# A change to a kernel

A Trainium2 kernel in raw Bass. Each change is traced through the code before it is run; then its result is given, and at the end why.

## The inputs

From the reference program:

~~~python
D_MODEL = 1024
BATCH = 1
SEQ = 256
DEPTH = 2
N_A = DEPTH // 2
N_B = DEPTH - N_A
N_EVEN = (DEPTH + 1) // 2
N_ODD = DEPTH // 2
SSM_GROUP = 16
N_GROUPS = D_MODEL // SSM_GROUP
SSM_STATE = 64
SSM_CHUNK = 128
DT_MIN = 1e-3
DT_MAX = 1e-1
N_HEADS = 8
HEAD_DIM = D_MODEL // N_HEADS
MOBA_BLOCK = 256
MOBA_TOPK = 3
QUERY_CHUNK = 16
ROPE_THETA = 500000.0
ROT_DIM = HEAD_DIM // 4
D_FF_DENSE = 2816
N_EXPERTS = 8
MOE_TOPK = 2
D_FF_EXPERT = 3584
MOE_ROWS = 256
NORM_EPS = 1e-6
NEG_INF = -1e30
kernel_name = "yoco_s5_moba_moe_hybrid"
_drawn_inputs = setup_inputs
def setup_inputs(seed: int = 0) -> dict:
    key = jax.random.key(seed)
    ks = jax.random.split(key, 24)
    f32 = jnp.float32
    D, G, P, Q = D_MODEL, N_GROUPS, SSM_STATE, SSM_GROUP
    HD = N_HEADS * HEAD_DIM
    nrm = lambda k, shape, s: jax.random.normal(k, shape, f32) * s
    x = jax.random.normal(ks[0], (BATCH, SEQ, D), f32)
    offset = jax.random.randint(ks[1], (BATCH, 1), 0, 4096, dtype=jnp.int32)
    positions = offset + jnp.arange(SEQ, dtype=jnp.int32)[None, :]
    norms = 1.0 + nrm(ks[2], (DEPTH, 4, D), 0.02)
    s5_lam_re = -0.5 + nrm(ks[3], (N_A, G, P), 0.01)
    s5_lam_im = math.pi * jnp.arange(P, dtype=f32)[None, None, :] + nrm(ks[4], (N_A, G, P), 0.01)
    s5_log_dt = jax.random.uniform(ks[5], (N_A, G), f32, math.log(DT_MIN), math.log(DT_MAX))
    s5_b_re = nrm(ks[6], (N_A, G, P, Q), (2 * Q) ** -0.5)
    s5_b_im = nrm(ks[7], (N_A, G, P, Q), (2 * Q) ** -0.5)
    s5_c_re = nrm(ks[8], (N_A, G, Q, P), 0.5)
    s5_c_im = nrm(ks[9], (N_A, G, Q, P), 0.5)
    s5_d = nrm(ks[10], (N_A, D), 0.5)
    s5_w_glu = nrm(ks[11], (N_A, D, 2 * D), D ** -0.5)
    kv_norm = 1.0 + nrm(ks[12], (D,), 0.02)
    w_kv = nrm(ks[13], (D, 2 * HD), D ** -0.5)
    w_q = nrm(ks[14], (N_B, D, HD), D ** -0.5)
    w_o = nrm(ks[15], (N_B, HD, D), HD ** -0.5)
    ffn_w1 = nrm(ks[16], (N_EVEN, D, D_FF_DENSE), D ** -0.5)
    ffn_w3 = nrm(ks[17], (N_EVEN, D, D_FF_DENSE), D ** -0.5)
    ffn_w2 = nrm(ks[18], (N_EVEN, D_FF_DENSE, D), D_FF_DENSE ** -0.5)
    moe_router = nrm(ks[19], (N_ODD, D, N_EXPERTS), D ** -0.5)
    moe_bias = nrm(ks[20], (N_ODD, N_EXPERTS), 0.01)
    moe_w1 = nrm(ks[21], (N_ODD, N_EXPERTS, D, D_FF_EXPERT), D ** -0.5)
    moe_w3 = nrm(ks[22], (N_ODD, N_EXPERTS, D, D_FF_EXPERT), D ** -0.5)
    moe_w2 = nrm(ks[23], (N_ODD, N_EXPERTS, D_FF_EXPERT, D), D_FF_EXPERT ** -0.5)
    return {"x": x, "positions": positions, "norms": norms,
            "s5_lam_re": s5_lam_re, "s5_lam_im": s5_lam_im, "s5_log_dt": s5_log_dt,
            "s5_b_re": s5_b_re, "s5_b_im": s5_b_im, "s5_c_re": s5_c_re, "s5_c_im": s5_c_im,
            "s5_d": s5_d, "s5_w_glu": s5_w_glu,
            "kv_norm": kv_norm, "w_kv": w_kv, "w_q": w_q, "w_o": w_o,
            "ffn_w1": ffn_w1, "ffn_w3": ffn_w3, "ffn_w2": ffn_w2,
            "moe_router": moe_router, "moe_bias": moe_bias,
            "moe_w1": moe_w1, "moe_w3": moe_w3, "moe_w2": moe_w2}
def setup_inputs(seed=0):
    import zlib
    import numpy as np
    out = dict(_drawn_inputs(seed))
    spreads = {}
    factors = {}
    for name, (base, spread) in spreads.items():
        noise = np.random.default_rng([zlib.crc32(name.encode()), seed]).standard_normal(out[name].shape)
        drawn = base * np.exp(spread * noise) if base else spread * noise
        out[name] = __import__('jax').numpy.asarray(drawn.astype(out[name].dtype))
    for name, factor in factors.items():
        out[name] = (out[name] * factor).astype(out[name].dtype)
    return out
~~~

## The kernel

This version passes the check below. Parts that the changes do not touch are left out, as marked.

~~~python
from contextlib import ExitStack
import numpy as np
import concourse.bass as bass
from concourse import mybir
F32 = mybir.dt.float32
F32R = mybir.dt.float32r
I32 = mybir.dt.int32
ALU = mybir.AluOpType
ACT = mybir.ActivationFunctionType
AX_X = mybir.AxisListType.X
P = 128
D = 1024
S = 256
NT = S // P
KT = D // P
G, NSTATE, CH = 64, 64, 16
STEP = 8
NC = S // STEP
GB = 8
NB = G // GB
GQ = G // 4
HEADS, DH, ROT = 8, 128, 32
HALF = ROT // 2
FD = 2816
E, FE = 8, 3584
BK = 512
# ... lines 27 to 49 left out
SPLIT = 3
# ... lines 51 to 68 left out
FFN_ORDER = swiglu_pieces(FULL + 1, True)
ORDER = swiglu_pieces(UNITS, False)
GLU0 = 0
FFN0 = GLU0 + len(GLU_ORDER)
KV0 = FFN0 + len(FFN_ORDER)
# ... lines 74 to 83 left out
        self.eng, self.sem, self.n, self.extra = eng, sem, 0, 0
# ... lines 85 to 99 left out
def trunk(nc, a, out, until="all"):
    ctx = ExitStack()
    with ctx:
        def sb(name, shape, dt=F32):
            return ctx.enter_context(nc.sbuf_tensor(name, shape, dt))
        sems = {}
        def sem(name):
            if name not in sems:
                sems[name] = ctx.enter_context(nc.semaphore(name))
            return sems[name]
        x = sb("x", [P, NT, D])
        xn = sb("xn", [P, NT, D])
# ... lines 112 to 115 left out
        tri = sb("tri", [P, P])
        ones = sb("ones", [P, P])
# ... lines 118 to 120 left out
        gcol = sb("gcol", [P, 8, KT])
        kvcol = sb("kvcol", [P, KT])
# ... lines 123 to 128 stand in the diff
        rt = sb("rt", [P, 9, NT, E])
        rs = sb("rs", [P, 8, NT])
        slot = sb("slot", [P, NT, E + 1])
        wgt = sb("wgt", [P, NT, E + 1])
        count = sb("count", [P, E + 1], I32)
        posi = sb("posi", [P, NT], I32)
        posf = sb("posf", [P, NT])
        freq = sb("freq", [P, HALF])
        rope_sin = sb("rope_sin", [P, NT * HALF])
        rope_cos = sb("rope_cos", [P, NT * HALF])
        rope_tmp = sb("rope_tmp", [P, NT * HALF])
        small = sb("small", [P, 14, G])
        with nc.sbuf_tensor("s5_ring", [P, 28672], F32) as ring, nc.sbuf_tensor("s5_work", [P, 15900], F32) as work:
# ... lines 142 to 149 left out
        mix_at = sb("mix", [P, NT * D])
        late = sb("late", [P, 7900])
        ps = ctx.enter_context(nc.psum_tensor("ps", [P, 8, BK], F32))
# ... lines 153 to 161 left out
        mix = view(mix_at, 0, NT, D)
# ... lines 163 to 184 left out
        ytile = view(work, 10304, STEP, GQ, CH)
        xT = [t[:].rearrange("p (k s) -> p k s", s=S) for t in (xT_hi, xT_lo)]
        hidT = [hidT_hi, hidT_lo]
        tmpT = view(late, 2048, KT, S)
# ... lines 189 to 204 left out
        def bcast_last(ap, n):
            return ap.rearrange("p (k o) -> p k o", o=1).broadcast_to([P, ap.shape[1], n])
        def bcast_mid(ap, n):
            return ap.rearrange("p (o k) -> p o k", o=1).broadcast_to([P, n, ap.shape[1]])
# ... lines 209 to 226 left out
        class Splitter:
            def __init__(self, make, at, end):
                self.make, self.at, self.end = make, at, end
            def upto(self, n):
                for k in range(self.at, min(n, self.end)):
                    self.make(k, 0)
                self.at = max(self.at, min(n, self.end))
# ... lines 234 to 237 left out
        ffn, attn, moe = stop >= 1, stop >= 2, stop >= 3
        END = [FFN0, KV0, MOE0, MOE0 + SPLIT][stop]
        block = ctx.enter_context(nc.Block())
        @block.sync
        def _(sp):
# ... lines 243 to 249 left out
            sp.dma_start(posi[:], a["positions"]).then_inc(sem("pos_in"), 16)
# ... lines 251 to 254 left out
            sp.dma_start(gcol[:], a["norm_cols"]).then_inc(sem("const_in"), 16)
            sp.dma_start(kvcol[:], a["kv_norm"]).then_inc(sem("const_in"), 16)
            sp.dma_start(wr[:], a["moe_router"]).then_inc(sem("const_in"), 16)
            sp.dma_start(rbias[:], a["moe_bias"].broadcast_to([P, E])).then_inc(sem("const_in"), 16)
            for t in range(NT):
                sp.wait_ge(sem("h_ready"), t + 1)
                sp.dma_start(vtok[t * NC // NT:(t + 1) * NC // NT], xn[:, t, :]).then_inc(sem("v_in"), 16)
            sp.wait_ge(sem("toep_zero"), 1)
            for half in range(2):
                sp.wait_ge(sem("taps_ready"), NB // 2 * (half + 1))
                gs = slice(half * (G // 2), (half + 1) * (G // 2))
                for m in range(STEP):
                    sp.dma_start(toep[CH * m:CH * (m + 1), gs, CH * m:P],
                                 taps[half][0:CH, :, 0:P - CH * m]).then_inc(sem("toep_in"), 16)
            def load(n, src, down=False, cols=BK):
# ... lines 270 to 272 left out
                sp.dma_start(dst[:, :, 0:cols] if cols < BK else dst, src).then_inc(landed[n % RING], 16)
# ... lines 274 to 282 left out
            sp.wait_ge(sem("toep_in"), 16 * 2 * STEP)
# ... lines 284 to 288 left out
            sp.wait_ge(sem("y_copied"), 1)
            for t in range(NT):
                for q in range(4):
                    rows = slice(q * NC + t * NC // NT, q * NC + (t + 1) * NC // NT)
                    sp.dma_start(mix[:, t, q * D // 4:(q + 1) * D // 4],
                                 ytile[rows].rearrange("c l g i -> c l (g i)")).then_inc(sem(f"y_in_{t}"), 16)
# ... lines 295 to 312 left out
            if moe:
                with sp.Fori(0, E) as i:
                    for c, (kind, j, k) in enumerate(ORDER):
                        n = MOE0 + c
                        w = a[f"moe_{kind}"][0, bass.ds(i, 1)]
                        if kind == "w2":
                            at = j * BK + k * 2 * P
                            src = w[:, at:at + 2 * P, :]
                        else:
                            src = w[:, 4 * k * P:4 * (k + 1) * P, j * BK:(j + 1) * BK]
                        sp.wait_ge(sem("low_ready"), i * PER_EXPERT + n - RING + 1)
                        sp.dma_start(piece(raw[:, n % RING, :], n, kind == "w2"),
                                     src.rearrange("o (k p) n -> p (o k) n", p=P)).then_inc(landed[n % RING], 16)
# ... lines 326 to 329 left out
        def _(pool):
            chain = Chain(pool, sem("pool_chain"))
            nc.gpsimd.memset(const[:, 0:1], EPS).then_inc(sem("eps_set"), 1)
            nc.gpsimd.memset(const[:, 1:2], HALF_PI).then_inc(sem("eps_set"), 1)
            nc.gpsimd.memset(const[:, 2:3], 0.0).then_inc(sem("eps_set"), 1)
# ... lines 335 to 340 left out
            for k in range(HALF):
                nc.gpsimd.memset(freq[:, k:k + 1], INV_FREQ[k]).then_inc(sem("iotas"), 1)
# ... lines 343 to 351 left out
            nc.gpsimd.memset(ones[:], 1.0).then_inc(sem("masks_ready"), 1)
# ... lines 353 to 358 left out
            pool.wait_ge(sem("iotas"), 3 + HALF)
# ... lines 360 to 387 left out
        def _(act):
            chain = Chain(act, sem("act_chain"))
            squared = [0]
            def squares(rows, ready=None):
                for t in range(NT):
                    if ready:
                        act.wait_ge(sem(ready), t + 1)
                    nc.scalar.activation(xn[:, t, :], rows[t], ACT.Square, accum_out=ss[:, t:t + 1])\
                        .then_inc(sem("squared"), 1)
                squared[0] += NT
            def root():
# ... lines 399 to 404 stand in the diff
                if n in TAIL_PIECES:
                    act.wait_ge(sem("ffn_tail"), 32)
                if n >= SPLIT:
                    act.wait_ge(sem("used"), i * PER_EXPERT + n - SPLIT + 1)
                nc.scalar.activation(high[:, n % SPLIT, :], raw[:, n % RING, :], ACT.Copy)\
                    .then_inc(sem("high_ready"), 1)
            pieces = Splitter(make_high, 0, END)
# ... lines 412 to 417 left out
            def high_of(src, dst, ready):
                nc.scalar.activation(dst, src, ACT.Copy).then_inc(sem(ready), 1)
# ... lines 420 to 452 left out
            def trig(src, sin, cos, tmp, unit, ready, done):
                act.wait_ge(sem(ready), 1)
                chain(nc.scalar.activation(tmp, src, ACT.Abs))
# ... lines 456 to 462 stand in the diff
                .then_inc(sem("v_grouped"), 1)
            act.wait_ge(sem("v_grouped"), 1)
            nc.scalar.activation(toep, const[:, 2:3].rearrange("p (g m) -> p g m", g=1).broadcast_to([P, G, P]),
# ... lines 466 to 480 left out
            for b in range(NB):
# ... lines 482 to 485 left out
                act.wait_ge(sem("taps_made"), b + 1)
                half, at = b // (NB // 2), (b % (NB // 2)) * GB
# ... lines 488 to 497 stand in the diff
            for n in range(NT):
                pieces.upto(4 * n + 3 + SPLIT)
                used(4 * n + 3)
                for t in range(NT):
                    if n >= 1:
# ... lines 503 to 508 stand in the diff
            if ffn:
                squares(x_rows, "added_0")
                high_of_xT("ffn")
                root()
# ... lines 513 to 518 stand in the diff
            if attn:
                squares(x_rows, "added_1")
                def heads(t, bank, dst, name):
                    nc.scalar.activation(dst, ps[:, bank, :], ACT.Copy, scale=rstd[:, t:t + 1])\
# ... lines 523 to 536 left out
                for b in range(4):
                    act.wait_ge(sem("k_transposed"), b + 1)
# ... lines 539 to 545 left out
                for b in range(4):
                    act.wait_ge(sem("q_transposed"), b + 1)
# ... lines 548 to 550 left out
                for h in range(HEADS + 3):
# ... lines 552 to 564 left out
                    if 2 <= h < HEADS + 2:
                        k = h - 2
                        act.wait_ge(sem("prob_transposed"), k + 1)
                        if k >= 2:
                            act.wait_ge(sem("o_made"), k - 1)
# ... lines 570 to 575 stand in the diff
                root()
                pieces.upto(MOE0 + SPLIT)
            if moe:
                squares(x_rows, "added_2")
# ... lines 580 to 587 left out
                def hidden(i, blocks):
# ... lines 589 to 593 left out
                    for half in range(2):
# ... lines 595 to 598 left out
                        for b in range(blocks):
                            last = nc.scalar.activation(y_rows[:, b, half * BK:(half + 1) * BK],
                                                        ps[:, 4 + 2 * b + half, :], ACT.Copy)
                        last.then_inc(sem("y_rows"), 1)
# ... lines 603 to 606 left out
                act.wait_ge(sem("routed"), 1)
                for b in range(BLOCKS):
                    by_blocks(act, 0, high_of_expert(b))
                with act.Fori(0, E) as i:
                    act.wait_ge(sem("weighted_T"), i + 1)
                    nc.scalar.activation(weightedT, ps[:, 3, :].rearrange("p (t s) -> p t s", t=BLOCKS), ACT.Copy)\
# ... lines 613 to 618 stand in the diff
        @block.vector
        def _(dve):
            chain = Chain(dve, sem("dve_chain"))
            rooted = [0]
            TT, TS, STT = nc.vector.tensor_tensor, nc.vector.tensor_scalar, nc.vector.scalar_tensor_tensor
# ... lines 624 to 627 left out
            def reduce_angle(v, tmp):
                chain(TS(tmp, v, INV_2PI, ROUND, ALU.mult, ALU.add))
                chain(TS(tmp, tmp, -ROUND, None, ALU.add))
                chain(STT(out=v, in0=tmp, scalar=-TWO_PI_HI, in1=v, op0=ALU.mult, op1=ALU.add))
                chain(STT(out=v, in0=tmp, scalar=-TWO_PI_LO, in1=v, op0=ALU.mult, op1=ALU.add))
                return TS(v, v, PI_BELOW, -PI_BELOW, ALU.min, ALU.max)
# ... lines 634 to 645 left out
            dve.wait_ge(sem("iotas"), 3 + HALF)
            chain(TT(zr, lr, dt, ALU.mult))
            chain(TT(zi, li, dt, ALU.mult))
            chain(TS(m8, zr, float(STEP), None, ALU.mult))
            TT(mag, bcast_mid(zr, NPOW), bcast_last(powers[:], G), ALU.mult).then_inc(sem("mag_in"), 1)
            chain(reduce_angle(zi, tmp))
            chain(TS(zi, zi, INV_2PI, None, ALU.mult))
            chain(TT(ang, bcast_mid(zi, NPOW), bcast_last(powers[:], G), ALU.mult))
# ... lines 654 to 664 stand in the diff
            chain(TT(sinn, sinn, mag, ALU.mult))
            re, im = slice(0, 64), slice(64, P)
            up, down = slice(0, STEP + 1), slice(STEP + 1, NPOW)
# ... lines 668 to 700 left out
            for b in range(2 * NB):
# ... lines 702 to 716 left out
                TT(dst, dst, prod[b % 2][:, 0:GB * n * CH].rearrange("p (g n i) -> p g n i", n=n, i=CH),
                   ALU.add).then_inc(sem("summed"), 1)
# ... lines 719 to 727 left out
            chain(TT(bsum, bsum, state, ALU.add))
            flat = "p g c -> p (g c)"
            nc.vector.tensor_tensor_scan(state.rearrange(flat), decay.rearrange(flat), bsum.rearrange(flat),
# ... lines 731 to 736 stand in the diff
            dve.wait_ge(sem("gain_b_in"), 16)
# ... lines 738 to 752 stand in the diff
                    .then_inc(sem("low_ready"), 1)
            pieces = Splitter(make_low, 0, END)
            def used(n, i=0):
                dve.wait_ge(sem("used"), i * PER_EXPERT + n + 1)
            def swiglu(base, i, walk, order, at0, units, blocks, scaled=False):
                one, at = BLOCKS // blocks, {q: at0 + c for c, q in enumerate(order)}
                end = at0 + len(order)
                for j in range(units + 1):
# ... lines 761 to 767 left out
                    if j < units:
# ... lines 769 to 772 left out
                        for b in range(blocks):
# ... lines 774 to 777 left out
                            if scaled:
                                ins = STT(out=hid[b][:, 0:w], in0=up3, scalar=rstd[:, b:b + 1],
                                          in1=gate_sb[b][:, 0:w], op0=ALU.mult, op1=ALU.mult)
# ... lines 781 to 786 stand in the diff
                TT(xT[1][:, 2 * b:2 * b + 2, :], ps[:, b, :].rearrange("p (k s) -> p k s", k=2),
                   xT[0][:, 2 * b:2 * b + 2, :].bitcast(F32), ALU.subtract).then_inc(sem("gT_ready"), 1)
            for n in range(NT):
                pieces.upto(4 * n + 3 + SPLIT)
# ... lines 791 to 794 left out
            mix_rows = [mix[:, t, :] for t in range(NT)]
            def post(rows, gain, gain_sem, name):
                inverse_root()
                dve.wait_ge(sem(gain_sem), 16)
                for t in range(NT):
                    chain(STT(out=xn[:, t, :], in0=rows[t], scalar=rstd[:, t:t + 1], in1=gain[:],
                              op0=ALU.mult, op1=ALU.mult))
                    TT(x[:, t, :], x[:, t, :], xn[:, t, :], ALU.add).then_inc(sem(name), 1)
            def by_channel(name, gains):
                for b in range(4 + 1):
                    if b < 4:
                        dve.wait_ge(sem("q_in_transposed" if name == "q" else name + "_transposed"), b + 1)
                        TT(tmpT[:, 2 * b:2 * b + 2, :], ps[:, b, :].rearrange("p (k s) -> p k s", k=2),
                           bcast_last(gains[:, 2 * b:2 * b + 2], S), ALU.mult).then_inc(sem(name + "_v"), 1)
                    if b >= 1 and name != "moe":
                        dve.wait_ge(sem(name + "_high"), b)
                        TT(xT[1][:, 2 * b - 2:2 * b, :], tmpT[:, 2 * b - 2:2 * b, :],
                           xT[0][:, 2 * b - 2:2 * b, :].bitcast(F32), ALU.subtract).then_inc(sem(name + "_xT"), 1)
            def root_of_x():
                rooted[0] += 1
                dve.wait_ge(sem("root"), rooted[0])
                nc.vector.reciprocal(rstd[:], sd[:]).then_inc(sem("rstd_ready"), 1)
            post(mix_rows, gain_a, "gain_1_in", "added_0" if ffn else "x_final")
            if ffn:
                dve.wait_ge(sem("const_in"), 64)
                by_channel("ffn", gcol[:, 2, :])
                pieces.upto(FFN0 + SPLIT)
# ... lines 822 to 827 stand in the diff
                pieces.upto(KV0 + SPLIT)
                root_of_x()
                dve.wait_ge(sem("rope_done"), 2)
                turned = [0]
                def turn_heads(t, rows, done):
                    src = rows.rearrange("p (h d) -> p h d", d=DH)
# ... lines 834 to 841 left out
                    TT(x2, rot[2], rot[3], ALU.add).then_inc(sem(done), 1)
# ... lines 843 to 879 left out
                            .then_inc(sem("oT_ready"), 1)
                pieces.upto(MOE0 + SPLIT - 1)
                post([product_rows(2 * t) for t in range(NT)], gain_a, "gain_3_in", "added_2" if moe else "x_final")
                pieces.upto(MOE0 + SPLIT)
            if moe:
                by_channel("moe", gcol[:, 6, :])
                inverse_root()
                lg, eq, cand, oh1, oh2, sel, w, iota_e, far = (rt[:, k] for k in range(9))
                m1, i1, m2, i2, gap, den, w1, w2 = (rs[:, k, :] for k in range(8))
                wide = lambda ap: bcast_last(ap, E)
                chain(nc.vector.tensor_copy(iota_e, bcast_mid(iota_c[:, 0:E], NT)))
                chain(TS(far, iota_e, 99.0, None, ALU.add))
                dve.wait_ge(sem("logits"), 1)
                for t in range(NT):
                    chain(STT(out=lg[:, t, :], in0=ps[:, 4, t * E:(t + 1) * E], scalar=rstd[:, t:t + 1],
                              in1=rbias[:], op0=ALU.mult, op1=ALU.add))
                for m, i, oh in ((m1, i1, oh1), (m2, i2, oh2)):
                    chain(nc.vector.reduce_max(m, lg, AX_X))
                    chain(TT(eq, lg, wide(m), ALU.is_equal))
                    chain(STT(out=cand, in0=eq, scalar=-99.0, in1=far, op0=ALU.mult, op1=ALU.add))
                    chain(nc.vector.tensor_reduce(i, cand, axis=AX_X, op=ALU.min))
                    chain(TT(oh, iota_e, wide(i), ALU.is_equal))
                    if oh is oh1:
                        chain(STT(out=lg, in0=oh, scalar=NEG, in1=lg, op0=ALU.mult, op1=ALU.add))
                TT(gap, m2, m1, ALU.subtract).then_inc(sem("gap_ready"), 1)
                TT(sel, oh1, oh2, ALU.add).then_inc(sem("sel_ready"), 1)
                for t in range(NT):
                    TS(xn[:, t, :], x[:, t, :], rstd[:, t:t + 1], None, ALU.mult).then_inc(sem("moe_xn"), 1)
                dve.wait_ge(sem("gap_exp"), 1)
                chain(TS(den, gap, 1.0, None, ALU.add))
# ... lines 910 to 912 left out
                chain(TT(w, oh2, wide(w2), ALU.mult))
                chain(TT(w, w, cand, ALU.add))
                chain(nc.vector.tensor_copy(wgt[:, :, 0:E], w))
                chain(nc.vector.memset(wgt[:, :, E:E + 1], 0.0))
                dve.wait_ge(sem("places"), 1)
                place = ps[:, 5, 0:NT * E].rearrange("p (t e) -> p t e", t=NT)
                chain(STT(out=cand, in0=place, scalar=1.0, in1=sel, op0=ALU.add, op1=ALU.mult))
                chain(TS(slot[:, :, 0:E], cand, -1.0, None, ALU.add))
                chain(nc.vector.memset(slot[:, :, E:E + 1], -1.0))
                chain(nc.vector.memset(count[:, E:E + 1], 0))
                nc.vector.tensor_copy(count[:, 0:E], ps[:, 6, 0:E]).then_inc(sem("routed"), 1)
                for t in range(NT):
                    nc.vector.memset(acc[:, t, :], 0.0).then_inc(sem("added"), 2)
                dve.wait_ge(sem("added"), 4)
                dve.wait_ge(sem("routed"), 1)
                def one_hots(i):
# ... lines 929 to 935 left out
                def gathered_in(b):
                    def steps(i, blocks):
                        if b < blocks:
                            dve.wait_ge(sem("gathered"), after(i * BLOCKS, 0, b, blocks))
                            TT(tmpTe[:, b], ps[:, 2 * b:2 * b + 2, :].rearrange("p b (k s) -> p (b k) s", s=P),
                               bcast_last(gcol[:, 6, :], P), ALU.mult).then_inc(sem("expert_v"), BLOCKS // blocks)
# ... lines 942 to 955 left out
                with dve.Fori(0, E) as i:
# ... lines 957 to 962 left out
                    for k, q in enumerate((0, 2, 1, 3)):
                        dve.wait_ge(sem("combined"), i * 4 + k + 1)
                        dst = acc[:, q // 2, (q % 2) * BK:(q % 2 + 1) * BK]
                        TT(dst, dst, ps[:, 4 + q, :], ALU.add).then_inc(sem("added"), 1)
# ... lines 967 to 970 left out
        def _(pe):
            mm = nc.tensor.matmul
# ... lines 973 to 982 left out
            def up_half(banks, lhs, n, k, i=0):
# ... lines 984 to 987 left out
                for b, bank in enumerate(banks):
                    for f in range(4):
                        last = mm3(ps[:, bank, :], lhs(b, 4 * k + f), [t[:, f, :] for t in w],
                                   k == 0 and f == 0, k == 1 and f == 3)
                last.then_inc(sem("used"), 1)
            def swiglu(base, i, order, at0, units, blocks, lhs, y_free, around_last_T=None,
                       up_banks_free=lambda: None):
                one, at = BLOCKS // blocks, {q: at0 + c for c, q in enumerate(order)}
                for j in range(units + 1):
# ... lines 997 to 1000 left out
                    if j >= 1:
# ... lines 1002 to 1005 left out
                        for b in range(blocks):
                            pe.wait_ge(sem("hid_ready"), after(base, j - 1, b, blocks))
                            for f in range(m):
                                last = nc.tensor.transpose(ps[:, 2 + b, f * P:(f + 1) * P],
                                                           hid[b][:, f * P:(f + 1) * P], ident[:])
                            last.then_inc(sem("hid_T"), one)
# ... lines 1012 to 1015 left out
                    if j >= 1:
# ... lines 1017 to 1019 left out
                        for k in range(m // 2):
# ... lines 1021 to 1024 left out
                            for half in range(2):
                                for b in range(blocks):
                                    for f in range(2):
                                        last = mm3(ps[:, 4 + 2 * b + half, :],
# ... lines 1029 to 1031 left out
                                if ends and half == 0 and around_last_T:
                                    last.then_inc(sem("first_halves"), 1)
                            last.then_inc(sem("used"), 1)
                    if j < units and width(order, j, units) == BK:
                        if j == 0:
                            up_banks_free()
                        for k in range(2):
# ... lines 1039 to 1052 stand in the diff
                last = nc.tensor.transpose(ps[:, g // 16, (g % 16) * NC:(g % 16 + 1) * NC],
                                           vgrp[:, g].rearrange("p l i -> p (l i)"), ident[0:NC, 0:NC])
            last.then_inc(sem("u_transposed"), 1)
            def chunk_sums(b):
                pe.wait_ge(sem("wint_ready"), b + 1)
                for k in range(GB):
                    g = b * GB + k
                    q, at = g % 4, (g // 4) % 4 * P
                    last = mm(ps[32 * q:32 * q + 32, 4 + g // 16, at:at + P], useq[:, g, :],
                              wint[b % 2][:, k, :], start=True, stop=True, tile_position=(0, 32 * q))
                last.then_inc(sem("chunk_sums"), 1)
            pe.wait_ge(sem("useq_ready"), 1)
            for b in range(NB):
# ... lines 1066 to 1068 left out
                for k in range(GB):
                    last = nc.tensor.transpose(ps[:, 2 * (b % 2) + k // 4, (k % 4) * P:(k % 4 + 1) * P],
                                               ba[b % 2][:, k, :], ident[:])
                last.then_inc(sem("ba_transposed"), 1)
# ... lines 1073 to 1075 left out
            def swap_parts(src):
                flat = src.rearrange("p g c -> p (g c)")
                for b in range(4):
                    last = mm(ps[:, 4 + b, :], swap[:], flat[:, b * BK:(b + 1) * BK], start=True, stop=True)
                last.then_inc(sem("swapped"), 1)
            pe.wait_ge(sem("swap_ready"), 1)
            for b in range(NB):
                if b == 2:
                    pe.wait_ge(sem("sums_copied"), 1)
                    for k in range(G // 4):
                        last = nc.tensor.transpose(ps[:, 4 + k // 4, (k % 4) * P:(k % 4 + 1) * P],
                                                   sums[:, k, :], ident[:])
                    last.then_inc(sem("sums_T"), 1)
# ... lines 1089 to 1094 left out
                for k in range(GB):
                    g = b * GB + k
                    last = mm(ps[0:CH, 2 * (b % 2) + k // 4, (k % 4) * P:(k % 4 + 1) * P], bstk[:, g, :],
                              ca[:, g, 0:STEP, :].rearrange("p n i -> p (n i)"), start=True, stop=True)
                last.then_inc(sem("taps_made"), 1)
# ... lines 1100 to 1102 left out
            pe.wait_ge(sem("toep_in"), 16 * 2 * STEP)
            for own in (True, False):
                if not own:
                    pe.wait_ge(sem("states_ready"), 1)
                for g4 in range(GQ):
                    for q in range(4):
                        g = q * GQ + g4
                        dst = ps[32 * q:32 * q + 32, (0 if own else 4) + g4 // 4, (g4 % 4) * P:(g4 % 4 + 1) * P]
                        if own:
                            left, right = useq[:, g, :], toep[:, g, :]
                        else:
                            left = sprev[:, g, 0:NC]
                            right = ca[:, g, 1:STEP + 1, :].rearrange("p n i -> p (n i)")
# ... lines 1116 to 1144 stand in the diff
                    up_half([2 * c + t for t in range(NT)], by_token, n, k)
# ... lines 1146 to 1152 stand in the diff
                    if h < HEADS:
                        if h >= 3:
                            pe.wait_ge(sem("exped"), NT * (h - 2))
                        s = ps[:, SCORES[h % 3], :]
                        mm(s[:, 0:P], qT[:, h, 0:P], kT[:, h, 0:P], start=True, stop=False)
                        mm(s[:, 0:P], ident[:], mask[:], start=False, stop=True)
# ... lines 1159 to 1162 left out
                    if 2 <= h < HEADS + 2:
# ... lines 1164 to 1167 left out
                        for m in range(3):
                            last = nc.tensor.transpose(ps[:, 2 + k % 2, m * P:(m + 1) * P],
                                                       prob[k % 3][:, m * P:(m + 1) * P], ident[:])
                        last.then_inc(sem("prob_transposed"), 1)
                    if h >= 3:
# ... lines 1173 to 1177 left out
                        mm(ps[:, 4 + k % 2, 0:P], v[:, 0, cols], probT[k % 2][:, 0, :], start=True, stop=True)
                        mm(ps[:, 4 + k % 2, P:S], v[:, 0, cols], probT[k % 2][:, 1, :], start=True, stop=False)
                        mm(ps[:, 4 + k % 2, P:S], v[:, 1, cols], probT[k % 2][:, 2, :], start=False, stop=True)\
                            .then_inc(sem("o_made"), 1)
                pe.wait_ge(sem("oT_ready"), HEADS)
                for n in range(O0, MOE0):
# ... lines 1184 to 1191 stand in the diff
                        last = mm(ps[:, 4, t * E:(t + 1) * E], tmpT[:, kt, t * P:(t + 1) * P], wr[:, kt, :],
                                  start=(kt == 0), stop=(kt == KT - 1))
                last.then_inc(sem("logits"), 1)
                pe.wait_ge(sem("sel_ready"), 1)
                pe.wait_ge(sem("masks_ready"), 3)
                sel = rt[:, 5]
                mm(ps[:, 5, 0:E], tri[:], sel[:, 0, :], start=True, stop=True)
                mm(ps[:, 5, E:2 * E], ones[:], sel[:, 0, :], start=True, stop=False)
                mm(ps[:, 5, E:2 * E], tri[:], sel[:, 1, :], start=False, stop=True)
                mm(ps[:, 6, 0:E], ones[:], sel[:, 0, :], start=True, stop=False)
                mm(ps[:, 6, 0:E], ones[:], sel[:, 1, :], start=False, stop=True).then_inc(sem("places"), 1)
                def gather_half(i, b, half):
                    pe.wait_ge(sem("onehot_ready"), NT * i + NT)
                    for k in range(4):
                        kt = 4 * half + k
                        for t in range(NT):
                            last = mm(ps[:, 2 * b + half, k * P:(k + 1) * P],
                                      xn[:, t, kt * P:(kt + 1) * P], onehot[:, t, b * P:(b + 1) * P],
# ... lines 1210 to 1229 left out
                def combine(i, blocks):
                    for q in (0, 2, 1, 3):
                        t, half = q // 2, q % 2
                        pe.wait_ge(sem("y_rows"), 2 * i + half + 1)
                        for b in range(blocks):
                            last = mm(ps[:, 4 + q, :], weightedT[:, b, t * P:(t + 1) * P],
                                      y_rows[:, b, half * BK:(half + 1) * BK], start=(b == 0), stop=(b == blocks - 1))
                        last.then_inc(sem("combined"), 1)
                pe.wait_ge(sem("routed"), 1)
# ... lines 1239 to 1242 left out
                with pe.Fori(0, E) as i:
                    pe.wait_ge(sem("xTe_ready"), (i + 1) * BLOCKS)
                    pe.wait_ge(sem("weighted_ready"), NT * i + NT)
                    for b in range(BLOCKS):
                        for t in range(NT):
                            last = nc.tensor.transpose(ps[:, 3, b * S + t * P:b * S + (t + 1) * P],
                                                       weighted[:, t, b * P:(b + 1) * P], ident[:])
                    last.then_inc(sem("weighted_T"), 1)
# ... lines 1251 to 1269 left out
~~~

## The check

Each version is built for the chip and then run in the instruction-level simulator with its race detector on. The run must end, and the outputs must be finite and agree with the reference within bounds. A version can fail by a data race, a semaphore race, a deadlock, NaN or inf, wrong values, a read of memory that it has not written, or a refusal by the build. The simulator fills memory that was never written with NaN and refuses most reads of bytes that still belong to an earlier tile. The race detector takes semaphore waits and drains, with what follows from them, as order. Queue order serves between TensorE's matmuls and transposes, except in the row-tile case below; on another engine it does not order a compute instruction's write after an earlier compute instruction's read, whatever the distance. It also counts as data races, when nothing orders them, two engines on one PSUM bank and 32-partition quadrant, reads included; two matmuls from different row tiles of one tiling mode into one bank and quadrant; and two Pool instructions in which different Q7 cores both read or both write the same 16 partitions, the cores being counted from each operand's start partition. A wait on an engine's compute instruction covers its earlier compute instructions. Most reads of SBUF or PSUM bytes last written under another tensor's name are refused, padding included.

## Change 1, to the kernel above

~~~diff
--- before.py
+++ after.py
@@ -123,6 +123,7 @@
         ss = sb("ss", [P, NT])
         sd = sb("sd", [P, NT])
         rstd = sb("rstd", [P, NT])
+        scratch = sb("scratch", [P, 1])
         const = sb("const", [P, 3])
         wr = sb("wr", [P, KT, E])
         rbias = sb("rbias", [P, E])
@@ -399,6 +400,8 @@
                 act.wait_ge(sem("squared"), squared[0])
                 nc.scalar.activation(sd[:], ss[:], ACT.Sqrt, bias=const[:, 0:1], scale=1.0 / D)\
                     .then_inc(sem("root"), 1)
+            def load_root_table():
+                nc.scalar.activation(scratch[:], const[:, 0:1], ACT.Sqrt)
             x_rows, mix_rows = ([buf[:, t, :] for t in range(NT)] for buf in (x, mix))
             def make_high(n, i):
                 act.wait_ge(landed[n % RING], 16 * (n // RING + 1) + i * (16 * PER_EXPERT // RING))
@@ -456,7 +459,6 @@
                 nc.scalar.activation(sin, src, ACT.Sin, scale=unit).then_inc(sem(done), 1)
                 nc.scalar.activation(cos, tmp, ACT.Sin, bias=const[:, 1:2], scale=-unit).then_inc(sem(done), 1)
             trig(ang, sinn, cosn, tmpn, CYCLE, "ang_ready", "trig_ready")
-            trig(rope_sin[:], rope_sin[:], rope_cos[:], rope_tmp[:], 1.0, "rope_ready", "rope_done")
             act.wait_ge(sem("v_in"), 16 * NT)
             nc.scalar.activation(vgrp.rearrange("p g l i -> p l g i"),
                                  vtok.rearrange("p l (g i) -> p l g i", i=CH), ACT.Copy)\
@@ -488,10 +490,12 @@
                 nc.scalar.activation(taps[half][0:CH, at:at + GB, :], ps[0:CH, 2 * (b % 2):2 * (b % 2) + 2, :]
                                      .rearrange("p b (g m) -> p (b g) m", m=P), ACT.Copy)\
                     .then_inc(sem("taps_ready"), 1)
-            act.wait_ge(sem("gelu_in"), NT)
+            trig(rope_sin[:], rope_sin[:], rope_cos[:], rope_tmp[:], 1.0, "rope_ready", "rope_done")
+            act.wait_ge(sem("y_made"), 2)
+            pieces.upto(GLU0 + SPLIT)
             for t in range(NT):
+                act.wait_ge(sem("gelu_in"), t + 1)
                 nc.scalar.activation(xn[:, t, :], mix[:, t, :], ACT.Gelu_apprx_tanh).then_inc(sem("g_ready"), 1)
-            pieces.upto(GLU0 + SPLIT)
             for b in range(4):
                 act.wait_ge(sem("g_transposed"), b + 1)
                 high_of(ps[:, b, :].rearrange("p (k s) -> p k s", k=2), xT[0][:, 2 * b:2 * b + 2, :], "g_high")
@@ -503,6 +507,7 @@
                         act.wait_ge(sem("glu_out"), NT * (n - 1) + t + 1)
                     nc.scalar.activation(gate_sb[t], ps[:, 4 * n + 2 + t, :], ACT.Sigmoid)\
                         .then_inc(sem("glu_sig"), 1)
+            load_root_table()
             act.wait_ge(sem("glu_out"), NT * NT)
             squares(mix_rows)
             root()
@@ -513,6 +518,8 @@
                 pieces.upto(FFN0 + SPLIT)
                 act.wait_ge(sem("rstd_ready"), 1)
                 swiglu(0, 0, pieces, FFN_ORDER, FFN0, FULL + 1, NT, scaled=True)
+                load_root_table()
+                pieces.upto(KV0 + SPLIT - 1)
                 used(KV0 - 1)
                 squares([product_rows(4 + 2 * t) for t in range(NT)])
                 root()
@@ -570,6 +577,7 @@
                         nc.scalar.activation(probT[k % 2], ps[:, 2 + k % 2, 0:384]
                                              .rearrange("p (m s) -> p m s", m=3), ACT.Copy)\
                             .then_inc(sem("probT_ready"), 1)
+                load_root_table()
                 pieces.upto(MOE0 + SPLIT - 1)
                 used(MOE0 - 1)
                 squares([product_rows(2 * t) for t in range(NT)])
@@ -613,6 +621,7 @@
                         .then_inc(sem("weightedT_ready"), 1)
                     by_blocks(act, i, hidden)
                     by_blocks(act, i + 1, high_of_expert(1))
+                load_root_table()
                 act.wait_ge(sem("acc_done"), 1)
                 squares(mix_rows)
                 root()
@@ -654,11 +663,6 @@
             less_integer(ang, tmpn).then_inc(sem("ang_ready"), 1)
             chain(TS(r8, zi, float(STEP), None, ALU.mult))
             less_integer(r8, tmp).then_inc(sem("r8_ready"), 1)
-            dve.wait_ge(sem("pos_in"), 16)
-            chain(nc.vector.tensor_copy(posf[:], posi[:]))
-            chain(TT(rope_sin[:].rearrange("p (t k) -> p t k", t=NT), bcast_last(posf[:], HALF),
-                     bcast_mid(freq[:], NT), ALU.mult))
-            reduce_angle(rope_sin[:], rope_tmp[:]).then_inc(sem("rope_ready"), 1)
             dve.wait_ge(sem("mag_ready"), 2)
             dve.wait_ge(sem("trig_ready"), 2)
             chain(TT(cosn, cosn, mag, ALU.mult))
@@ -731,6 +735,11 @@
                                          0.0, ALU.mult, ALU.add).then_inc(sem("scanned"), 1)
             dve.wait_ge(sem("scanned"), 1)
             chain(TT(bsum, state, cos_c, ALU.mult))
+            dve.wait_ge(sem("pos_in"), 16)
+            chain(nc.vector.tensor_copy(posf[:], posi[:]))
+            chain(TT(rope_sin[:].rearrange("p (t k) -> p t k", t=NT), bcast_last(posf[:], HALF),
+                     bcast_mid(freq[:], NT), ALU.mult))
+            reduce_angle(rope_sin[:], rope_tmp[:]).then_inc(sem("rope_ready"), 1)
             dve.wait_ge(sem("swapped"), 2)
             chain(TT(decay, swapped, sin_c, ALU.mult))
             TT(sprev[:, :, 1:NC + 1], bsum, decay, ALU.subtract).then_inc(sem("states_ready"), 1)
@@ -738,15 +747,6 @@
             dve.wait_ge(sem("v_in"), 16 * NT)
             for t in range(NT):
                 chain(TT(xn[:, t, :], xn[:, t, :], gain_b[:], ALU.mult))
-            dve.wait_ge(sem("y_made"), 1)
-            own, before = (ps[:, k:k + 4, :].rearrange("p b (g l i) -> p (b g) l i", l=STEP, i=CH) for k in (0, 4))
-            y_all = ytile.rearrange("p l g i -> p g l i")
-            chain(nc.vector.tensor_copy(y_all, own))
-            dve.wait_ge(sem("y_made"), 2)
-            TT(y_all, y_all, before, ALU.add).then_inc(sem("y_copied"), 1)
-            for t in range(NT):
-                dve.wait_ge(sem(f"y_in_{t}"), 64)
-                TT(mix[:, t, :], mix[:, t, :], xn[:, t, :], ALU.add).then_inc(sem("gelu_in"), 1)
             def make_low(n, i):
                 dve.wait_ge(sem("high_ready"), i * PER_EXPERT + n + 1)
                 TT(low[:, n % SPLIT, :], raw[:, n % RING, :], high[:, n % SPLIT, :].bitcast(F32), ALU.subtract)\
@@ -781,6 +781,16 @@
                             else:
                                 ins = TT(hid[b][:, 0:w], gate_sb[b][:, 0:w], up3, ALU.mult)
                             ins.then_inc(sem("hid_ready"), one)
+            dve.wait_ge(sem("y_made"), 1)
+            own, before = (ps[:, k:k + 4, :].rearrange("p b (g l i) -> p (b g) l i", l=STEP, i=CH) for k in (0, 4))
+            y_all = ytile.rearrange("p l g i -> p g l i")
+            chain(nc.vector.tensor_copy(y_all, own))
+            dve.wait_ge(sem("y_made"), 2)
+            TT(y_all, y_all, before, ALU.add).then_inc(sem("y_copied"), 1)
+            pieces.upto(GLU0 + SPLIT - 1)
+            for t in range(NT):
+                dve.wait_ge(sem(f"y_in_{t}"), 64)
+                TT(mix[:, t, :], mix[:, t, :], xn[:, t, :], ALU.add).then_inc(sem("gelu_in"), 1)
             pieces.upto(GLU0 + SPLIT)
             for b in range(4):
                 dve.wait_ge(sem("g_high"), b + 1)
@@ -822,6 +832,7 @@
                 root_of_x()
                 dve.wait_ge(sem("rstd_ready"), 1)
                 swiglu(0, 0, pieces, FFN_ORDER, FFN0, FULL + 1, NT, scaled=True)
+                pieces.upto(KV0 + SPLIT - 1)
                 post([product_rows(4 + 2 * t) for t in range(NT)], gain_b, "gain_2_in", "added_1" if attn else "x_final")
             if attn:
                 by_channel("kv", kvcol[:])
@@ -1039,14 +1050,17 @@
                             up_half([2 + b for b in range(blocks)], lhs, at[("w3", j, k)], k, i)
             def by_token(b, kt):
                 return [t[:, kt, b * P:(b + 1) * P] for t in xT]
-            def transposes(src, name, bank=0):
-                for b in range(4):
-                    for k in range(2):
-                        for t in range(NT):
+            def transposes(src, ready, name, bank=0):
+                for t in range(NT):
+                    if ready:
+                        pe.wait_ge(sem(ready), t + 1)
+                    for b in range(4):
+                        for k in range(2):
                             kt = 2 * b + k
                             last = nc.tensor.transpose(ps[:, bank + b, k * S + t * P:k * S + (t + 1) * P],
                                                        src[:, t, kt * P:(kt + 1) * P], ident[:])
-                    last.then_inc(sem(name), 1)
+                        if t == NT - 1:
+                            last.then_inc(sem(name), 1)
             pe.wait_ge(sem("ident_ready"), 1)
             pe.wait_ge(sem("v_grouped"), 1)
             for g in range(G):
@@ -1116,29 +1130,26 @@
                         last = mm(dst, left, right, start=True, stop=True, tile_position=(0, 32 * q))
                 last.then_inc(sem("y_made"), 1)
             pe.wait_ge(sem("y_copied"), 1)
-            pe.wait_ge(sem("g_ready"), NT)
-            transposes(xn, "g_transposed")
+            transposes(xn, "g_ready", "g_transposed")
             channels_ready("gT_ready")
             for n in range(NT):
                 for c in range(4):
                     up_half([4 * n + 2 * (c // 2) + t for t in range(NT)], by_token, GLU0 + 4 * n + c, c % 2)
             if ffn:
-                pe.wait_ge(sem("added_0"), NT)
-                transposes(x, "ffn_transposed")
+                transposes(x, "added_0", "ffn_transposed")
                 channels_ready("ffn_xT")
                 swiglu(0, 0, FFN_ORDER, FFN0, FULL + 1, NT, by_token, lambda: None)
             if attn:
-                pe.wait_ge(sem("added_1"), NT)
-                transposes(x, "kv_transposed")
+                transposes(x, "added_1", "kv_transposed")
                 channels_ready("kv_xT")
                 for n in range(KV0, Q0):
                     c, k = divmod(n - KV0, 2)
                     up_half([2 * c + t for t in range(NT)], by_token, n, k)
                 pe.wait_ge(sem("k_copied"), 2 * NT)
-                transposes(x, "q_in_transposed")
+                transposes(x, None, "q_in_transposed")
                 pe.wait_ge(sem("k_turned"), 2 * NT)
                 pe.wait_ge(sem("v_copied"), 2 * NT)
-                transposes(mix, "k_transposed", 4)
+                transposes(mix, None, "k_transposed", 4)
                 channels_ready("q_xT")
                 for n in range(Q0, O0):
                     c, k = divmod(n - Q0, 2)
@@ -1146,7 +1157,7 @@
                 pe.wait_ge(sem("q_copied"), 2 * NT)
                 pe.wait_ge(sem("q_turned"), 2 * NT)
                 pe.wait_ge(sem("kT_ready"), 4)
-                transposes(mix, "q_transposed", 4)
+                transposes(mix, None, "q_transposed", 4)
                 pe.wait_ge(sem("qT_ready"), 4)
                 pe.wait_ge(sem("masks_ready"), 3)
                 for h in range(HEADS + 3):
@@ -1184,8 +1195,7 @@
                     c, k = divmod(n - O0, 2)
                     up_half([2 * t + c for t in range(NT)], by_token, n, k)
             if moe:
-                pe.wait_ge(sem("added_2"), NT)
-                transposes(x, "moe_transposed")
+                transposes(x, "added_2", "moe_transposed")
                 pe.wait_ge(sem("moe_v"), 4)
                 for t in range(NT):
                     for kt in range(KT):
~~~

### Trace

1. The diff in order.
 - `scratch` [P,1] is added; `load_root_table()` writes it from `const[:, 0:1]` with Sqrt on ScalarE, and it is called four times.
 - ScalarE's rope `trig` moves below the taps loop. Its VectorE producer moves below the scan.
 - ScalarE now waits `y_made` 2, makes three high pieces, then runs each Gelu at `gelu_in` t+1.
 - ScalarE and VectorE make pieces KV0 and KV0+1 before the FFN post-norm.
 - VectorE's y copy and mix add move below the `pieces` definition, with two low pieces between.
 - `transposes` makes t the outer loop and takes a `ready` semaphore, waiting t+1. Callers are g, ffn, kv, moe (with `ready`) and q_in, k, q (with None).

2. `scratch`: who reads it, and are its writes ordered? Nothing reads it. Between calls ScalarE runs `squares(...)` and `root()`, whose `act.wait_ge(sem("squared"), squared[0])` waits on later ScalarE instructions and so covers the earlier scratch write. Input and output are SBUF fp32, which ScalarE may use. `const[:, 0:1]` is the bias of every `root()`; its first `eps_set` wait is in left-out lines. Growth is 4 bytes of data per partition, so no sum is needed.

3. Rope: can the move form a cycle? VectorE waits `pos_in` (SP, early), copies, multiplies and increments `rope_ready`, then waits `swapped` 2, which comes from TensorE. ScalarE waits `rope_ready` after its last `taps_ready`. VectorE needs no rope result until `dve.wait_ge(sem("rope_done"), 2)` in attention. `freq` was covered by the earlier `iotas` wait. The four steps of `reduce_angle` are chained except the last, which carries `rope_ready`. No cycle in the printed lines.

4. The removed ScalarE chain wait used to stand between the ang Sin reads and the `vgrp` write. Could `vgrp` share bytes with `ang` or `tmpn`? Those views are in left-out lines, so the printed code gives no overlap. The next wait, `v_grouped`, covers the `toep` fill.

5. High pieces before Gelu: n = 0, 1, 2 wait `landed[0..2]` and no `used`, since n < SPLIT. ScalarE first waits `y_made` 2, so TensorE has finished reading the S5 operands. Is there a cycle through SP? SP's `y_copied` comes from VectorE before its `pieces.upto(GLU0 + SPLIT - 1)`, so SP's y DMAs do not depend on the pieces. Where SP issues loads 0..2 is left out, but no printed load waits on a Gelu.

6. Low pieces 0 and 1 precede the `y_in` waits, the third follows them. Does a low slot cover `ytile`, still read by the y DMAs? Where `low` lies is not printed; slot 2 is written only after both `y_in` waits of 64 (4 DMAs of 16 each). Nothing printed gives an overlap for slots 0 and 1.

7. Gelu per t: VectorE adds `mix[:, 0, :]` with `xn[:, 0, :]`, increments `gelu_in` to 1, and ScalarE overwrites `xn[:, 0, :]` while VectorE reads `xn[:, 1, :]`. These are disjoint bytes. TensorE at `g_ready` 1 reads only `src[:, 0, ...]`. Its earlier `y_copied` wait frees banks 0 to 3, whose last reader was the y copy.

8. `transposes` counts: at t=0 there is no increment; at t=1 each b increments once, after its k=1 transpose. Totals are 4 per call, as consumers expect with `b + 1`, and increment b+1 covers both t columns of bank b. The counts hold. What changes is that at t=0 all of banks 0..3 are written, before the second `ready` increment.

9. So which banks are still read when `ready` is 1?
 - "added_0": `post(mix_rows, ...)` reads SBUF `mix`, not PSUM. The GLU's bank reads precede it through `glu_out`. Clear.
 - "added_1": `post([product_rows(4 + 2 * t) ...])`. The down product writes `ps[:, 4 + 2 * b + half, :]`, so rows t=1 are banks 6 and 7. TensorE writes banks 0 to 3. Disjoint.

10. "added_2": `post([product_rows(2 * t) for t in range(NT)], gain_a, "gain_3_in", "added_2" ...)`. The O projection writes `up_half([2 * t + c for t in range(NT)], ...)`, c in 0, 1: t=0 in banks 0, 1 and t=1 in banks 2, 3. In `post`, t=0: the chained STT reads banks 0, 1, then `TT(x[:, 0, :], ...).then_inc(added_2)` makes 1. At t=1: STT reads banks 2, 3, and only then a TT makes 2.

11. TensorE runs `transposes(x, "added_2", "moe_transposed")` with bank=0. It waits `added_2` ≥ 1, then for b = 0..3 transposes `x[:, 0, kt]` into `ps[:, b, k*256 : k*256+128]`. At b=2 and 3 it writes banks 2 and 3, columns 0 to 127 and 256 to 383, all 128 partitions.

12. Does anything order these writes after VectorE's t=1 STT? The next TensorE wait on that path is `added_2` ≥ 2, after all sixteen t=0 transposes. The removed `pe.wait_ge(sem("added_2"), NT)` was the line that ordered them. ScalarE's `squares([product_rows(2 * t)])` is finished by then through `squared` and `root`, so only VectorE's read is open. No printed wait closes the suspicion. The Trainium skill's PSUM page says a TensorE write and a VectorE access on one bank and quadrant at once collide, even at different columns; here the very columns overlap as well.

13. Pieces KV0 and KV0+1: make_high for KV0+1 waits `used` ≥ KV0-1, meaning piece KV0-2 is consumed, which TensorE does without the post-norm. ScalarE makes high before its `squares`, VectorE makes low before `post`, so no cycle arises.

14. Weighing: the overlap of TensorE's t=0 transposes with VectorE's t=1 read of banks 2 and 3 is unordered on every schedule, since it rests on a missing semaphore edge. The unseen layouts in steps 4 to 6 are only possible concerns. The forecast is a data race on PSUM at the MoE input transposes.

Verdict before the run: it fails with a data race (chance of passing: 4 in 100).

### Result

The version failed with a data race.

~~~text
PsumBankConflict: PSUM bank conflict (core 0): PE WRITE(ps) and the earlier DVE READ(ps) both use PSUM bank 2, partitions 0-31, and nothing orders them: the earlier instruction is DVE instruction #342 and engine PE is only synchronized with DVE instructions through #341.
Prior Instruction I-2595 : DVE TensorScalarPtr out=[dt.float32@xn_set+1024:[[2048, 128], [1, 1024]]] in=[dt.float32@ps_set+1024:[[4096, 128], [1, 1024]], dt.float32@rstd_set+1:[[2, 128], [1, 1]], dt.float32@gain_a_set:[[1024, 128], [1, 1024]]] op0=AluOpType.mult reverse0=False op1=AluOpType.mult reverse1=False apply_transpose=False is_tensor_scalar_addr=False is_scalar_tensor_tensor=True is_tensor_tensor_scan=False negate_second_output=False  update:S[dve_chain]++1
Current Instruction I-5588 :  PE Matmult out=[dt.float32@ps_set+1024:[[4096, 128], [1, 128]]] in=[dt.float32@ident_set:[[128, 128], [1, 128]], dt.float32@x_set+512:[[2048, 128], [1, 128]]] start_tensor_calc=True stop_tensor_calc=True is_transpose=True tile_size=(128, 128) tile_position=(0, 0) 
~~~

## Trying a fix

Steps 10 to 12 found this fault. DVE #342 is the `added_2` post-norm's t=1 `STT`, reading `ps` from column 1024 (bank 2); PE I-5588 is the t=0 transpose to bank 2, synchronized only through #341, the first `added_2` increment. The other `ready` callers touch no such bank.

~~~diff
--- before.py
+++ after.py
@@ -1196,5 +1196,6 @@
                     up_half([2 * t + c for t in range(NT)], by_token, n, k)
             if moe:
-                transposes(x, "added_2", "moe_transposed")
+                pe.wait_ge(sem("added_2"), NT)
+                transposes(x, None, "moe_transposed")
                 pe.wait_ge(sem("moe_v"), 4)
                 for t in range(NT):
~~~

The second `added_2` increment is on the `TT` after the t=1 `STT`, so waiting for `NT` orders every MoE input transpose after the reads of banks 0 to 3. The `moe_transposed` count stays at four, and `post` waits for none of these transposes, so no cycle arises. The g, ffn and kv callers keep their waits per token tile. The remaining risk is a later fault hidden by this one, such as in the root-table load after the expert loop. Chance of passing: 91 in 100.

The patched version passed the check.

The pass confirms the cause and bears out the moved rope, early pieces and remaining per-tile waits together, none of them tested alone; the patched version was not run on a chip. Before the patch it was said that the other `ready` callers touch no such bank; they too write banks 0 to 3, but no read of those banks is still open when their first wait passes. The patch cures the fault. It gives up the per-tile start at the MoE input only, and holds back banks 0 and 1 too, whose t=0 reads are done; inside `transposes`, a second wait before b=2 could keep that part.

## Why change 1 failed

The deciding rule is that TensorE and VectorE must not use one PSUM bank and quadrant unordered. It stands in the check and on the Trainium skill's PSUM page. Before the change, `pe.wait_ge(sem("added_2"), NT)` kept the transposes behind both tiles' reads. By that page a chip is at risk too: the collision raises an error and colliding reads mostly return wrong data; here the columns overlap as well.

The trace in hindsight. Steps 10 to 12 decided it: banks, semaphore values and the missing wait all hold.

Two counts in the trace are wrong, without effect on the verdict. Step 12 speaks of sixteen t=0 transposes, but `transposes` makes eight per t (four b, two k). Step 3 speaks of four steps in `reduce_angle`, but it has five: four are chained and the fifth carries `rope_ready`.

Steps 4 to 6 rested on left-out layouts. Step 9's claim that the GLU's bank reads are clear through `glu_out` holds: ScalarE waits `glu_out` at `NT * NT` before the squares and root that `post` depends on. The patched version keeps the moved rope, the early pieces and the per-t waits of the other callers, so in the simulator those doubts close.

To carry over. When a wait for all token tiles is split into one wait per tile, list every PSUM bank and quadrant that the released TensorE work writes. Check that every access of another engine there, the producer's reads for later tiles included, is still ordered with those writes or lies in another bank or quadrant.
